# A change to a kernel

A Trainium2 kernel in raw Bass. Each change is traced through the code before it is run; then its result is given, and at the end why.

## The inputs

From the reference program:

~~~python
D_MODEL = 1024
BATCH = 1
SEQ = 512
DEPTH = 1
GRID_W = 64
CTX_LEN = 256
RET_HEADS = 4
RET_W = D_MODEL // 2
RET_HEAD_DIM = RET_W // RET_HEADS
MLSTM_HEADS = 4
MLSTM_W = D_MODEL // 2
MLSTM_HEAD_DIM = MLSTM_W // MLSTM_HEADS
MIX_W = RET_W + MLSTM_W
GATE_COLS = 4 * MLSTM_HEADS
IN_COLS = 4 * RET_W + 4 * MLSTM_W + GATE_COLS
CONV_W = 3
CHUNK = 128
ROPE_BASE = 10000.0
N_EXPERTS = 64
TOP_K = 8
N_GROUPS = 8
TOPK_GROUPS = 4
EXPERT_FF = 256
SHARED_FF = 256
ROUTED_SCALE = 2.5
EXPERT_BLOCK = 128
N_MOD = 6
EPS = 1e-6
kernel_name = 'hybrid_retention_mlstm_moe_dit_block'
_drawn_inputs = setup_inputs
def setup_inputs(seed: int = 0) -> dict:
    key = jax.random.key(seed)
    ks = jax.random.split(key, 24)
    f32 = jnp.float32
    def nrm(k, shape, scale):
        return jax.random.normal(k, shape, f32) * scale
    D = D_MODEL
    decay_base = jnp.asarray(np.log(-np.log(1.0 - 2.0 ** (-5.0 - np.arange(RET_HEADS)))), dtype=f32)
    fb = jnp.linspace(3.0, 6.0, MLSTM_HEADS, dtype=f32)
    zb = jnp.zeros((MLSTM_HEADS,), f32)
    gate_base = jnp.stack([zb, fb, zb, fb])
    return {
        'x': nrm(ks[0], (BATCH, SEQ, D), 1.0),
        'c': nrm(ks[1], (BATCH, D), 1.0),
        'ctx': nrm(ks[2], (BATCH, CTX_LEN, D), 1.0),
        'c_ctx': nrm(ks[3], (D,), 1.0),
        'w_mod': nrm(ks[4], (DEPTH, D, N_MOD * D), D ** -0.5),
        'b_mod': nrm(ks[5], (DEPTH, N_MOD * D), 0.02),
        'norm_g': 1.0 + nrm(ks[6], (DEPTH, 4, D), 0.05),
        'w_in': nrm(ks[7], (DEPTH, D, IN_COLS), D ** -0.5),
        'ret_log_decay': decay_base[None, None, :] + nrm(ks[8], (DEPTH, 2, RET_HEADS), 0.1),
        'ret_norm_g': 1.0 + nrm(ks[9], (DEPTH, RET_W), 0.05),
        'mlstm_conv_w': nrm(ks[10], (DEPTH, CONV_W, 2 * MLSTM_W), CONV_W ** -0.5),
        'mlstm_conv_b': nrm(ks[11], (DEPTH, 2 * MLSTM_W), 0.02),
        'mlstm_gate_b': gate_base[None] + nrm(ks[12], (DEPTH, 4, MLSTM_HEADS), 0.1),
        'mlstm_norm_g': 1.0 + nrm(ks[13], (DEPTH, MLSTM_W), 0.05),
        'w_out': nrm(ks[14], (DEPTH, MIX_W, D), MIX_W ** -0.5),
        'w_router': nrm(ks[15], (DEPTH, D, N_EXPERTS), D ** -0.5),
        'router_bias': nrm(ks[16], (DEPTH, N_EXPERTS), 0.01),
        'w_gate': nrm(ks[17], (DEPTH, N_EXPERTS, D, EXPERT_FF), D ** -0.5),
        'w_up': nrm(ks[18], (DEPTH, N_EXPERTS, D, EXPERT_FF), D ** -0.5),
        'w_down': nrm(ks[19], (DEPTH, N_EXPERTS, EXPERT_FF, D), EXPERT_FF ** -0.5),
        'ws_gate': nrm(ks[20], (DEPTH, D, SHARED_FF), D ** -0.5),
        'ws_up': nrm(ks[21], (DEPTH, D, SHARED_FF), D ** -0.5),
        'ws_down': nrm(ks[22], (DEPTH, SHARED_FF, D), SHARED_FF ** -0.5),
    }
def setup_inputs(seed=0):
    import zlib
    import numpy as np
    out = dict(_drawn_inputs(seed))
    spreads = {}
    factors = {'mlstm_conv_b': 6.794}
    for name, (base, spread) in spreads.items():
        noise = np.random.default_rng([zlib.crc32(name.encode()), seed]).standard_normal(out[name].shape)
        drawn = base * np.exp(spread * noise) if base else spread * noise
        out[name] = jnp.asarray(drawn.astype(out[name].dtype))
    for name, factor in factors.items():
        out[name] = (out[name] * factor).astype(out[name].dtype)
    return out
~~~

## The kernel

This version passes the check below. Parts that the changes do not touch are left out, as marked.

~~~python
from contextlib import ExitStack
import numpy as np
import concourse.bass as bass
from concourse import mybir
F32 = mybir.dt.float32
I32 = mybir.dt.int32
U32 = mybir.dt.uint32
ALU = mybir.AluOpType
ACT = mybir.ActivationFunctionType
AX = mybir.AxisListType
P = 128
D = 1024
KD = D // P
# ... lines 14 to 20 left out
NE, TOPK, NG = 64, 8, 8
FF = 256
# ... lines 23 to 26 left out
U = 3
MAX_BLOCKS = NE + SEQ * TOPK // P - 1
ITERS = -(-MAX_BLOCKS // U)
LIST = U * ITERS + 4
CODES = NE + 1
LEVELS = SEQ // P
SMALL = P // 2
TRASH = SEQ
CONST = {}
_at = 0
for _name, _n in [("ident", P), ("iota", P), ("iota64", P), ("ones", P), ("le", P), ("lt", P), ("relp", P), ("reln", P),
                  ("negf", P), ("negb", P), ("ge", P), ("p", 1), ("rp", 1), ("p1", 1), ("rp1", 1),
                  ("trash", 1), ("half", 1), ("slot", 1), ("tok1", TL), ("eps", 1), ("sel", H * P), ("cos", TL * 64), ("sin", TL * 64)]:
# ... lines 40 to 42 left out
def constants():
# ... lines 44 to 66 left out
    put("slot", p % U * 3)
# ... lines 68 to 106 left out
NSLOT = 3
NBANK = 6
def build(nc, t, out, upto=5):
    ctx = ExitStack()
    with ctx:
        def sb(name, shape, dt=F32):
            return ctx.enter_context(nc.sbuf_tensor(name, shape, dt))
        def sem(name):
            return ctx.enter_context(nc.semaphore(name))
# ... lines 116 to 118 left out
        CT = sb("CT", [P, NCONST])
# ... lines 120 to 141 left out
        WCOL = sb("WCOL", [P, U, 1])
        TOK = sb("TOK", [P, U, 1])
        RHS = sb("RHS", [P, U, TL, 3])
        PS = ctx.enter_context(nc.psum_tensor("PS", [P, 8, 512], F32))
# ... lines 146 to 189 left out
        ld_const, ld_vec, ld_x, ld_xc, ld_wg = (sem(n) for n in ("ld_const", "ld_vec", "ld_x", "ld_xc", "ld_wg"))
        slab_ld = [sem(f"slab_ld{s}") for s in range(NSLOT)]
        ps_full = sem("ps_full")
        ps_free = [sem(f"ps_free{b}") for b in range(NBANK)]
        cc_ok, ss_ok, std_ok, xn_ok, moda_ok, silu_ok, rope_own = (sem(n) for n in (
            "cc_ok", "ss_ok", "std_ok", "xn_ok", "moda_ok", "silu_ok", "rope_own"))
        ld_small, rarg_ok, rdec_ok, em_ok, em_used = (sem(n) for n in (
            "ld_small", "rarg_ok", "rdec_ok", "em_ok", "em_used"))
        ms_st = [sem(f"ms_st{i}") for i in range(2)]
        dve_own, act_own, pool_own = (sem(n) for n in ("dve_own", "act_own", "pool_own"))
# ... lines 200 to 210 left out
        with nc.Block() as block:
            @block.sync
            def _(sp):
# ... lines 214 to 220 left out
                for n in range(SLABS):
                    slot = n % NSLOT
# ... lines 223 to 232 left out
                    sp.dma_start(slab[slot], src).then_inc(slab_ld[slot], 16)
# ... lines 234 to 239 left out
            def _(act):
# ... lines 241 to 265 left out
                for n, (what, _, i) in enumerate(jobs):
                    bank = n % NBANK
                    full = PS[:, bank, :]
                    if what == "vec":
                        evacuated(act, n)
                        nc.scalar.activation(CC[:, :, :].rearrange("p s k -> p (s k)"), VECT[:, 0:16], ACT.Silu).then_inc(cc_ok, 1)
# ... lines 272 to 277 left out
                    if what in ("mk", "mkc", "mq"):
                        evacuated(act, n)
                        dst = {"mk": MKT[:, i, :], "mkc": MKTC[:, i, :], "mq": MQT[:, i, :]}[what]
                        nc.scalar.activation(dst, ACC[:, n_silu % 2, 0:(CTX if what == "mkc" else SEQ)], ACT.Silu).then_inc(silu_ok, 1)
# ... lines 282 to 284 left out
                    if what == "mod1":
                        ins = nc.scalar.copy(MODROW[:, i * 512:(i + 1) * 512], PS[0:2, bank, :])
# ... lines 287 to 290 left out
                    elif what == "gate":
                        ins = nc.scalar.copy(GT[:, :, :].rearrange("p c n -> p (c n)"), full[:, 0:96])
                    elif what in ("mv", "rv", "rk"):
                        lat, cx = {"mv": (MV, MVC), "rv": (RV, RVC), "rk": (RK, RKC)}[what]
                        dst = lat[:, i] if i < TL else cx[:, i - TL]
                        ins = nc.scalar.copy(dst[:, :, 0:HD], full.rearrange("p (h d) -> p h d", h=H))
                    elif what == "mkT":
                        dst = MK[:, i] if i < TL else MKC[:, i - TL]
                        ins = nc.scalar.copy(dst, full.rearrange("p (h d) -> p h d", h=H))
                    elif what in ("rkT", "rqT"):
                        dst = (RKT if what == "rkT" else RQT)[:, :, i * P:(i + 1) * P]
                        ins = nc.scalar.copy(dst, full.rearrange("p (h d) -> p h d", h=H))
                    elif what == "rg":
                        ins = nc.scalar.activation(RG[:, i, :], full, ACT.Silu)
                    elif what == "mo":
                        ins = nc.scalar.activation(MO[:, i, :], full, ACT.Sigmoid)
                    elif what == "mod2":
                        if i >= 2:
                            act.wait_ge(ms_st[i % 2], 16 * (i // 2))
                        ins = nc.scalar.copy(ACC[0:1, i % 2, :], full[0:1, :])
                    ins.then_inc(ps_free[bank], 1)
# ... lines 312 to 317 left out
            def _(dve):
# ... lines 319 to 345 left out
                for n, (what, _, i) in enumerate(jobs):
                    bank = n % NBANK
                    full = PS[:, bank, :]
                    if what == "vec":
                        dve.wait_ge(ps_full, n + 1)
                        nc.vector.tensor_copy(VECT[:, :], full[:, 0:72]).then_inc(ps_free[bank], 1)
                        evacuated(dve, n)
                    elif what == "modT":
# ... lines 354 to 357 left out
                        nc.vector.tensor_tensor(MM[:, :, :], mt, bmod, ALU.add).then_inc(ps_free[bank], 1)
# ... lines 359 to 361 left out
                    elif what in ("mk", "mkc", "mq"):
# ... lines 363 to 371 left out
                        nc.vector.scalar_tensor_tensor(out=acc[:, 0:N - 1], in0=full[:, 1:N], scalar=w[2], in1=acc[:, 0:N - 1],
                                                       op0=ALU.mult, op1=ALU.add).then_inc(ps_free[bank], 1)
                        n_conv += 1
                    elif what == "rq" or what == "rk" and i < TL:
# ... lines 376 to 390 left out
                        nc.vector.tensor_tensor(dst[:, :, 64:128], a[:, :, 1, :], b[:, :, 1, :], ALU.add).then_inc(ps_free[bank], 1)
# ... lines 392 to 394 left out
            def _(pe):
                pe.wait_ge(ld_const, 16)
                pe.wait_ge(ld_vec, 16 * 6)
                for n, (what, s, i) in enumerate(jobs):
                    bank = n % NBANK
                    full = PS[:, bank, :]
                    if n >= NBANK:
                        pe.wait_ge(ps_free[bank], n // NBANK)
# ... lines 403 to 496 left out
        ld_gb, gT_full, gT_out, rows_ok, nl_ok, exp_ok, tt_ok, tt_zero = (sem(n) for n in (
            "ld_gb", "gT_full", "gT_out", "rows_ok", "nl_ok", "exp_ok", "tt_ok", "tt_zero"))
        col_full, col_ok, dpb_full, dpb_ok = (sem(n) for n in ("col_full", "col_ok", "dpb_full", "dpb_ok"))
        r_sc, r_out, r_in, r_st, m_qk, m_a, m_num, m_in, m_st = (sem("pe_" + n) for n in (
            "r_sc", "r_out", "r_in", "r_st", "m_qk", "m_a", "m_num", "m_in", "m_st"))
        pt_ok, or_ok, s_ok, z_ok, pt2_ok, nd_ok, c_ok, om_ok = (sem("dve_" + n) for n in (
            "pt", "or", "s", "z", "pt2", "nd", "c", "om"))
        ro_ok, kd_ok, e_ok, kw_ok, ti_ok = (sem("act_" + n) for n in ("ro", "kd", "e", "kw", "ti"))
        with nc.Block() as block:
# ... lines 506 to 513 left out
            def _(act):
                for g in range(CHUNKS):
                    pos = TC + g if g < TL else g - TL
                    act.wait_ge(gT_full, g + 1)
                    nc.scalar.copy(GR[:, :, pos * P:(pos + 1) * P],
# ... lines 519 to 524 left out
                nc.scalar.copy(TTd[0:4], AR).then_inc(exp_ok, 1)
# ... lines 526 to 530 left out
                for n in range(UNITS):
# ... lines 532 to 547 left out
                    if n in KINDS["intra"]:
                        act.wait_ge(r_out, upto_unit("intra", n))
                        nc.scalar.copy(OR[:, c], PS[:, 1, :].rearrange("p (h n) -> p h n", h=H)).then_inc(ro_ok, 1)
# ... lines 551 to 797 left out
        BLF = pr(19456, 6 * LIST, 1).rearrange("p (a n) -> p a n", a=6)
        ld_wo, ld_wr, ld_sh, ld_bc, ld_fold, ld_gain, ld_rb = (sem("ld_" + n) for n in ("wo", "wr", "sh", "bc", "fold", "gain", "rb"))
        gated, bn_ok, sd_ok, yn_ok, yT_full, yT_out, z_full, z_out, sq_ok, x1_ok, sq2_ok, hp_ok, h_st, h_st2, hT_full, hT_out = (sem("c_" + n) for n in (
            "gated", "bn", "sd", "yn", "yTf", "yTo", "zf", "zo", "sq", "x1", "sq2", "hp", "hst", "hst2", "hTf", "hTo"))
        r_full, sc_ok, sg_full, su_full, ss_silu, hid_ok, sT_full, sT_out, sd_full, sd_out, y_st, zero_ok = (sem("c_" + n) for n in (
            "rf", "sc", "sgf", "suf", "silu", "hid", "sTf", "sTo", "sdf", "sdo", "yst", "zero"))
        y_st2 = sem("c_yst2")
        sc_done = sem("sc_done")
        msk_ok, rank_full, cnt_full, cmp_in, cmp_ok, list_full, pend_full, bl_ok = (sem("c_" + n) for n in (
# ... lines 807 to 834 left out
        with nc.Block() as block:
# ... lines 836 to 858 left out
            def _(pool):
# ... lines 860 to 864 left out
                for lo in (0, SMALL):
                    pool.dma_start(y_dram[TRASH + lo:TRASH + lo + SMALL, :], ZERO[lo:lo + SMALL]).then_inc(sc_done, 16)
                pool.wait_ge(sc_done, 32)
            @block.scalar
            def _(act):
                def norm_std(i, dst, src_ss):
                    return nc.scalar.activation(dst, src_ss, ACT.Sqrt, bias=const("eps"), scale=1.0 / D)
                def mixed(i):
# ... lines 873 to 877 left out
                    nc.scalar.copy(YT.rearrange("p (b k) n -> p b (k n)", b=2), PS[:, 0:2, :]).then_inc(yT_out, 1)
                def residual(i):
# ... lines 880 to 887 left out
                    nc.scalar.copy(HT2[:, :, i * P:(i + 1) * P], PS[:, 4:6, :].rearrange("p b (k n) -> p (b k) n", n=P)).then_inc(hT_out, 1)
# ... lines 889 to 895 left out
                for i in range(TL):
# ... lines 897 to 899 left out
                    nc.scalar.activation(SHS[:, i % 2], PS[:, 0, 0:FF], ACT.Silu).then_inc(ss_silu, 1)
                    act.wait_ge(sT_full, i + 1)
                    nc.scalar.copy(SHT[:, i % 2], PS[:, 4, 0:FF].rearrange("p (c n) -> p c n", c=2)).then_inc(sT_out, 1)
# ... lines 903 to 905 left out
                    nc.scalar.copy(SHY[:, i % 2, 0:512], PS[:, 2, :]).then_inc(sd_out, 1)
                    nc.scalar.copy(SHY[:, i % 2, 512:1024], PS[:, 3, :]).then_inc(sd_out, 1)
            @block.vector
            def _(dve):
# ... lines 910 to 969 left out
                for i in range(TL):
# ... lines 971 to 974 left out
                    nc.vector.tensor_tensor(SHH[:, i % 2].rearrange("p (c n) -> p n c", c=2), SHS[:, i % 2].rearrange("p (n c) -> p n c", c=2),
                                            PS[:, 1, 0:FF].rearrange("p (n c) -> p n c", c=2), ALU.mult).then_inc(hid_ok, 1)
# ... lines 977 to 1003 left out
                code, expert, small, slot, level, full = (BLF[:, m, :] for m in range(6))
# ... lines 1005 to 1007 left out
                nc.vector.tensor_scalar(expert, e_j, float(NE - 1), None, ALU.min)
                nc.vector.tensor_copy(slot, slot_j)
                o(nc.vector.scalar_tensor_tensor(out=full, in0=level, scalar=float(-P), in1=n_j, op0=ALU.mult, op1=ALU.add))
                o(nc.vector.tensor_scalar(small, full, float(SMALL), None, ALU.is_le))
# ... lines 1012 to 1021 left out
            def _(pe):
# ... lines 1023 to 1051 left out
                def shared(i):
                    pe.wait_ge(hT_out, i + 1)
                    pe.wait_ge(ld_sh, 48)
                    if i == 0:
                        pe.wait_ge(yT_out, TL)
                    else:
                        pe.wait_ge(hid_ok, i)
                    for bank, w, done in ((0, SHG, sg_full), (1, SHU, su_full)):
                        for k in range(KD):
                            last = nc.tensor.matmul(PS[:, bank, 0:FF], HT2[:, k, i * P:(i + 1) * P], w[:, k, :], start=k == 0, stop=k == KD - 1)
                        last.then_inc(done, 1)
                def shared_down(i):
                    pe.wait_ge(hid_ok, i + 1)
                    if i == 0:
                        pe.wait_ge(hT_out, TL)
                        pe.wait_ge(x1_ok, TL)
                    else:
                        pe.wait_ge(sT_out, i)
                        pe.wait_ge(sd_out, 2 * i)
                    for c in range(2):
                        last = nc.tensor.transpose(PS[:, 4, c * P:(c + 1) * P], SHH[:, i % 2, c * P:(c + 1) * P], ident)
                    last.then_inc(sT_full, 1)
                    pe.wait_ge(sT_out, i + 1)
                    for half in range(2):
                        for c in range(2):
                            last = nc.tensor.matmul(PS[:, 2 + half, :], SHT[:, i % 2, c, :], SHD[:, c, half * 512:(half + 1) * 512], start=c == 0, stop=c == 1)
                    last.then_inc(sd_full, 1)
                transpose_y(0)
                project_y(0)
                for i in range(1, TL):
                    if i > 1:
                        transpose_h(i - 2)
                        router(i - 2)
                    transpose_y(i)
                    project_y(i)
                transpose_h(2)
                router(2)
                transpose_h(3)
                router(3)
                for i in range(TL):
                    shared(i)
                    shared_down(i)
                pe.wait_ge(msk_ok, TL)
                for i in range(TL):
                    out_i = PS[:, 6, 256 + i * NE:256 + (i + 1) * NE]
                    for j in range(i + 1):
                        last = nc.tensor.matmul(out_i, const("lt" if j == i else "ones"), MSK[:, j], start=j == 0, stop=j == i)
                last.then_inc(rank_full, 1)
                for i in range(TL):
                    last = nc.tensor.matmul(PS[0:NE, 7, 0:1], MSK[:, i], const("ones")[:, 0:1], start=i == 0, stop=i == TL - 1)
                last.then_inc(cnt_full, 1)
                pe.wait_ge(cmp_in, LEVELS - 1)
                nc.tensor.matmul(PS[0:NE, 7, 1:2], const("le", NE)[:, 0:NE], CNT[0:NE, 0:1], start=True, stop=True).then_inc(pend_full, 1)
                pe.wait_ge(cmp_ok, 1)
                nc.tensor.matmul(PS[0:1, 7, 2:2 + LIST], const("ones", NE)[:, 0:1], CMP[0:NE, :], start=True, stop=True)
                nc.tensor.matmul(PS[0:1, 7, 2 + LIST:2 + 2 * LIST], CNT[0:NE, 0:1], CMP[0:NE, :], start=True, stop=True)
                nc.tensor.matmul(PS[0:1, 7, 2 + 2 * LIST:2 + 3 * LIST], NTOK[0:NE, 0:1], CMP2[0:NE, :], start=True, stop=True)
                nc.tensor.matmul(PS[0:1, 7, 2 + 3 * LIST:2 + 4 * LIST], const("slot", NE), CMP2[0:NE, :], start=True, stop=True)
                nc.tensor.matmul(PS[0:1, 7, 2 + 4 * LIST:3 + 4 * LIST], CNT[0:NE, 0:1], const("ones", NE)[:, 0:1], start=True, stop=True)
                nc.tensor.matmul(PS[0:1, 7, 3 + 4 * LIST:4 + 4 * LIST + NE], CNT[0:NE, 0:1], const("lt", NE)[:, 0:NE + 1], start=True, stop=True).then_inc(list_full, 1)
        if upto == 3:
            return
        XB = pr(0, 1024 * U).rearrange("p (u n) -> p u n", u=U)
        XBT = pr(3072, 1024 * U).rearrange("p (u k n) -> p u k n", u=U, k=KD)
        YB = pr(6144, 1024 * U).rearrange("p (u n) -> p u n", u=U)
        OH = pr(9216, 512).rearrange("p (t n) -> p t n", t=TL)
        SG = pr(14336, FF * U).rearrange("p (u n) -> p u n", u=U)
        HB = pr(15104, FF * U).rearrange("p (u n) -> p u n", u=U)
        HBT = pr(15872, FF * U).rearrange("p (u n) -> p u n", u=U)
        EQ = pr(16640, U)
        EQ2 = pr(16644, U)
        WSLOT = RING.rearrange("p (s n) -> p s n", n=2048)
        weights = [("w_gate", 0, "e (p k) n -> e p (k n)", KD), ("w_up", 2048, "e (p k) n -> e p (k n)", KD),
                   ("w_down", 4096, "e (k p) n -> e p k n", 2)]
        w_src = [t[name][0].rearrange(how, k=k) for name, _, how, k in weights]
        y_half = y_dram.rearrange("r (s n) -> (r s) n", s=2)
        CODE, EXPERT, SMALLS, SLOT, BEFORE1 = (m * LIST for m in range(5))
        def entry(eng, what, j, hi):
            return eng.value_load(BLI[0:1, bass.ds(j + what, 1)], min_val=0, max_val=hi)
        w_ld = [[sem(f"{name}_ld{u}") for u in range(U)] for name, *_ in weights]
# ... lines 1132 to 1143 stand in the diff
        with nc.Block() as block:
            @block.sync
            def _(sp):
                def load(m, e, u):
                    dst, src = ring(u * 6144 + weights[m][1], 2048), w_src[m][bass.ds(e, 1)]
                    if m < 2:
                        src = src.rearrange("e p n -> (e p) n")
                    else:
                        dst, src = dst.rearrange("p (k n) -> p k n", k=2), src.rearrange("e p k n -> (e p) k n")
                    sp.dma_start(dst, src).then_inc(w_ld[m][u], 16)
                def gu_complete(u, count):
                    for m in range(2):
                        sp.wait_ge(w_ld[m][u], count)
                    sp.sem_inc(gu_arrived, 1)
                def down_complete(u, count):
                    sp.wait_ge(w_ld[2][u], count)
                    sp.sem_inc(down_arrived, 1)
                def blocks_before(e):
                    return sp.snap(sp.value_load(BLI[0:1, bass.ds(e + BEFORE1, 1)], min_val=1, max_val=MAX_BLOCKS + 1))
                def step(e, u, count):
                    gu_done, down_done = blocks_before(e - 2), blocks_before(e - 3)
                    sp.wait_ge(gu_full, gu_done)
                    for m in range(2):
                        load(m, e, u)
                    sp.wait_ge(y_full, down_done)
                    load(2, e - 1, (u - 1) % U)
                    gu_complete((u - 1) % U, count)
                    down_complete((u - 2) % U, count if u != 1 else count + (-16))
                for u in range(U):
                    for m in range(3 if u < U - 1 else 2):
                        load(m, u, u)
                for u in range(U - 1):
                    gu_complete(u, 16)
                down_complete(0, 16)
                with sp.Fori(1, NE // U) as i:
                    for u in range(U):
                        step(i * U + u, u, i * 16 + (16 if u else 0))
                step(NE - 1, 0, 16 * ((NE - 2) // U + 1))
                sp.wait_ge(y_full, blocks_before(NE - U))
                load(2, NE - 1, 0)
                gu_complete(0, 16 * ((NE - 1) // U + 1))
                down_complete(2, 16 * ((NE - 2) // U + 1))
                down_complete(0, 16 * ((NE - 1) // U + 1))
            @block.gpsimd
            def _(pool):
                def gather(j, u, v):
                    small = pool.snap(entry(pool, SMALLS, j, 1))
                    pool.wait_ge(idx_ok, v)
                    pool.sem_inc(gather_go, 1)
                    with pool.If(small > 0):
                        nc.gpsimd.indirect_dma_start(
                            out=XB[0:SMALL, u], out_offset=None, in_=h_dram,
                            in_offset=bass.IndirectOffsetOnAxis(ap=IDX[0:SMALL, u, 0:1], axis=0)).then_inc(x_ld[u], 16)
                    with pool.Else():
                        nc.gpsimd.indirect_dma_start(
                            out=XB[:, u], out_offset=None, in_=h_dram,
                            in_offset=bass.IndirectOffsetOnAxis(ap=IDX[:, u, 0:1], axis=0)).then_inc(x_ld[u], 16)
                for u in range(U):
                    gather(u, u, u + 1)
                pool.wait_ge(xT_full, 1)
                gather(U, 0, U + 1)
                n_rounds = rounds(pool)
                with pool.Fori(0, ITERS) as i:
                    with pool.If(i < n_rounds):
                        for u in range(U):
                            pool.wait_ge(xT_full, i * U + (u + 2))
                            gather(i * U + (u + 4), (u + 1) % U, i * U + (u + 5))
                            small = pool.snap(entry(pool, SMALLS, i * U + u, 1))
                            pool.wait_ge(y_act, i * U + (u + 2))
                            pool.wait_ge(y_dve, i * U + (u + 1))
                            pool.wait_ge(sidx_ok, i * U + (u + 1))
                            pool.wait_ge(sc_done, i * (16 * U) + 16 * (u + 2))
                            pool.sem_inc(scatter_go, 1)
                            with pool.If(small > 0):
                                nc.gpsimd.indirect_dma_start(
                                    out=y_half, out_offset=bass.IndirectOffsetOnAxis(ap=IDX[:, u, 2:3], axis=0),
                                    in_=YB[:, u, 0:512], in_offset=None, compute_op=ALU.add).then_inc(sc_done, 16)
                            with pool.Else():
                                nc.gpsimd.indirect_dma_start(
                                    out=y_dram, out_offset=bass.IndirectOffsetOnAxis(ap=IDX[:, u, 1:2], axis=0),
                                    in_=YB[:, u], in_offset=None, compute_op=ALU.add).then_inc(sc_done, 16)
                        pool.sem_inc(scatter_go, 1)
                pool.wait_ge(sc_done, n_rounds * (16 * U) + 32)
                pool.wait_ge(x_ld[U - 1], n_rounds * 16 + 16)
# ... lines 1228 to 1240 stand in the diff
                        ins = nc.scalar.copy(XBT[:, u, half * 4:half * 4 + 4, :], PS[:, 2 + half, :].rearrange("p (k n) -> p k n", k=4))
# ... lines 1242 to 1263 stand in the diff
                    code = entry(dve, CODE, j, CODES * LEVELS - 1)
                    nc.vector.tensor_copy(RHS[:, u, :, 0:2], RWLc[:, :, bass.ds(code, 1), :].rearrange("p t c w -> p t (c w)")).then_inc(rhs_ok, 1)
                    small = entry(dve, SMALLS, j, 1)
                    slots = CT[:, bass.ds(small * P + CONST["iota"][0], P)]
                    dve.wait_ge(rhs_ok, v)
                    for c in range(TL):
                        ins = nc.vector.tensor_scalar(OH[:, c], slots, RHS[:, u, c, 0:1], None, ALU.is_equal)
                    ins.then_inc(oh_ok, 1)
                def indices(u, v):
                    dve.wait_ge(idx_full, v)
                    nc.vector.tensor_scalar(IDX[:, u, 0:1], PS[:, 5, 1:2], 1.0, 0.0, ALU.subtract, ALU.max)
                    nc.vector.tensor_copy(WCOL[:, u], PS[:, 5, 0:1])
                    nc.vector.tensor_copy(TOK[:, u], PS[:, 5, 1:2]).then_inc(idx_ok, 1)
                def scatter_index(u, v):
                    dve.wait_ge(idx_ok, v)
                    nc.vector.tensor_scalar(EQ[:, u:u + 1], TOK[:, u], 0.0, const("trash"), ALU.is_equal, ALU.mult).then_inc(eq_ok, 1)
                    dve.wait_ge(eq_ok, v + v + (-1))
                    nc.vector.tensor_scalar(EQ2[:, u:u + 1], EQ[:, u:u + 1], 2.0, const("half"), ALU.mult, ALU.add).then_inc(eq_ok, 1)
                    nc.vector.tensor_scalar(IDX[:, u, 1:2], TOK[:, u], 1.0, EQ[:, u:u + 1], ALU.subtract, ALU.add)
# ... lines 1283 to 1302 stand in the diff
                n_rounds = rounds(dve)
# ... lines 1304 to 1328 stand in the diff
                    if not first:
                        pe.wait_ge(idx_ok, v + (-1))
                    pe.wait_ge(oh_ok, v)
                    for c in range(TL):
                        last = nc.tensor.matmul(PS[:, 5, 0:2], OH[:, c], RHS[:, u, c, 1:3], start=c == 0, stop=c == TL - 1)
                    last.then_inc(idx_full, 1)
                def transpose_x(u, arrived):
                    pe.wait_ge(x_ld[u], arrived)
                    for k in range(KD):
                        last = nc.tensor.transpose(PS[:, 2 + k // 4, (k % 4) * P:(k % 4 + 1) * P], XB[:, u, k * P:(k + 1) * P], ident)
                    last.then_inc(xT_full, 1)
# ... lines 1340 to 1346 stand in the diff
                    for c in range(2):
                        for half in range(2):
                            last = nc.tensor.matmul(PS[half * SMALL:(half + 1) * SMALL, 6, :], HBT[:, u, c * SMALL:(c + 1) * SMALL],
                                                    WSLOT[:, 3 * s + 2, c * 1024 + half * 512:c * 1024 + (half + 1) * 512], start=c == 0, stop=c == 1)
                    last.then_inc(y_full, 1)
                def by_slot(slot, products, u):
                    with pe.If(slot < 1):
                        products(u, 0)
                    with pe.Else():
                        with pe.If(slot < 4):
# ... lines 1357 to 1366 stand in the diff
                        by_slot(slot, gate_up_small, u)
                    with pe.Else():
                        pe.wait_ge(xT_out, v)
                        for k in range(KD):
                            last = nc.tensor.matmul(PS[:, 0, :], XBT[:, u, k, :], WSLOT[:, bass.ds(slot, 2), k * FF:(k + 1) * FF],
                                                    start=k == 0, stop=k == KD - 1)
                        last.then_inc(gu_full, 1)
                pe.sem_inc(gu_full, 1)
                pe.sem_inc(y_full, 1)
# ... lines 1376 to 1393 stand in the diff
                                for c in range(2):
# ... lines 1395 to 1401 stand in the diff
                                pe.wait_ge(h2T_out, i * U + (u + 1))
                                by_slot(slot, down_small, u)
                            with pe.Else():
                                pe.wait_ge(h2T_out, i * U + (u + 1))
                                for half in range(2):
                                    for c in range(2):
                                        last = nc.tensor.matmul(PS[:, 6 + half, :], HBT[:, u, c * P:(c + 1) * P],
# ... lines 1409 to 1415 stand in the diff
        TB2 = pr(0, 2 * D).rearrange("p (b n) -> p b n", b=2)
        RF = pr(2 * D, 2 * TL).rearrange("p (t n) -> p t n", n=2)
        yl_ld = [sem(f"yl_ld{i}") for i in range(TL)]
        fin_sq, fin_sd, fin_ok, out_st = (sem(n) for n in ("fin_sq", "fin_sd", "fin_ok", "out_st"))
        with nc.Block() as block:
            @block.sync
            def _(sp):
                for i in range(TL):
                    sp.dma_start(YL[:, i], y_dram[i * P:(i + 1) * P, :]).then_inc(yl_ld[i], 16)
                for i in range(TL):
                    sp.wait_ge(fin_ok, i + 1)
                    sp.dma_start(out[0, i * P:(i + 1) * P, :], X[:, i]).then_inc(out_st, 16)
                sp.wait_ge(out_st, 16 * TL)
            @block.scalar
            def _(act):
                for i in range(TL):
                    act.wait_ge(yl_ld[i], 16)
                    if i >= 2:
                        act.wait_ge(fin_ok, i - 1)
                    nc.scalar.activation(TB2[:, i % 2], YL[:, i], ACT.Square, accum_out=RF[:, i, 0:1]).then_inc(fin_sq, 1)
                    act.wait_ge(fin_sq, i + 1)
                    nc.scalar.activation(RF[:, i, 1:2], RF[:, i, 0:1], ACT.Sqrt, bias=const("eps"), scale=1.0 / D).then_inc(fin_sd, 1)
            @block.vector
            def _(dve):
                for i in range(TL):
                    dve.wait_ge(fin_sd, i + 1)
                    own(dve, dve_own, dve_n, nc.vector.reciprocal(RF[:, i, 1:2], RF[:, i, 1:2]))
                    own(dve, dve_own, dve_n, nc.vector.scalar_tensor_tensor(out=TB2[:, i % 2], in0=YL[:, i], scalar=RF[:, i, 1:2], in1=BC[:, 3],
                                                                            op0=ALU.mult, op1=ALU.mult))
                    nc.vector.tensor_tensor(X[:, i], X[:, i], TB2[:, i % 2], ALU.add).then_inc(fin_ok, 1)
NAMES = ["x", "c", "ctx", "c_ctx", "w_mod", "b_mod", "norm_g", "w_in", "ret_log_decay", "ret_norm_g", "mlstm_conv_w",
         "mlstm_conv_b", "mlstm_gate_b", "mlstm_norm_g", "w_out", "w_router", "router_bias", "w_gate", "w_up", "w_down",
         "ws_gate", "ws_up", "ws_down"]
def kernel(**inputs):
    import numpy as _np
    import concourse.bacc as _bacc
    from concourse import mybir as _mybir
    from concourse.bass_utils import run_bass_kernel_spmd as _run
    nc = _bacc.Bacc("TRN2", target_bir_lowering=False, num_devices=1)
    arrays, args = {}, {}
    for name in NAMES + ["consts"]:
        a = constants() if name == "consts" else _np.ascontiguousarray(inputs[name])
        arrays[f"in_{name}"] = a
        args[name] = nc.dram_tensor(f"in_{name}", a.shape, _mybir.dt.from_np(a.dtype), kind="ExternalInput").ap()
    out = nc.dram_tensor("out_0", (1, SEQ, D), F32, kind="ExternalOutput").ap()
    build(nc, args, out)
    r = _run(nc, [arrays], core_ids=[0])
    return r.results[0]["out_0"]
~~~

## The check

Each version is built for the chip and then run in the instruction-level simulator with its race detector on. The run must end, and the outputs must be finite and agree with the reference within bounds. A version can fail by a data race, a semaphore race, a deadlock, NaN or inf, wrong values, a read of memory that it has not written, or a refusal by the build. The simulator fills memory that was never written with NaN and refuses most reads of bytes that still belong to an earlier tile. The race detector takes semaphore waits and drains, with what follows from them, as order. Queue order serves between TensorE's matmuls and transposes, except in the row-tile case below; on another engine it does not order a compute instruction's write after an earlier compute instruction's read, whatever the distance. It also counts as data races, when nothing orders them, two engines on one PSUM bank and 32-partition quadrant, reads included; two matmuls from different row tiles of one tiling mode into one bank and quadrant; and two Pool instructions in which different Q7 cores both read or both write the same 16 partitions, the cores being counted from each operand's start partition. A wait on an engine's compute instruction covers its earlier compute instructions. Most reads of SBUF or PSUM bytes last written under another tensor's name are refused, padding included.

## Change 1, to the kernel above

~~~diff
--- before.py
+++ after.py
@@ -1132,12 +1132,11 @@
         x_ld = [sem(f"x_ld{u}") for u in range(U)]
         gu_full = sem("e_guf")
         gu_arrived, down_arrived = sem("gu_arrived"), sem("down_arrived")
-        act_round, dve_round, pe_round = (sem(n + "_round") for n in ("act", "dve", "pe"))
         rhs_ok, oh_ok, idx_full, eq_ok, idx_ok, xT_full, xT_out = (sem("e_" + n) for n in (
             "rhs", "oh", "idxf", "eq", "idx", "xTf", "xTo"))
         silu2_ok, hid2_ok, h2T_full, h2T_out, y_full, y_act, y_dve = (sem("e_" + n) for n in (
             "silu", "hid", "hTf", "hTo", "yf", "yact", "ydve"))
-        sidx_ok = sem("e_sidx")
+        sidx_ok, cleared = sem("e_sidx"), sem("cleared")
         gather_go, scatter_go = sem("gather_go"), sem("scatter_go")
         def rounds(eng):
             return eng.snap(eng.value_load(BLI[0:1, 4 * LIST + NE + 1:4 * LIST + NE + 2], min_val=1, max_val=ITERS))
@@ -1228,13 +1227,9 @@
                 pool.wait_ge(x_ld[0], n_rounds * 16 + 32)
             @block.scalar
             def _(act):
-                def silu(j, u, v):
-                    small = act.snap(entry(act, SMALLS, j, 1))
+                def silu(u, v):
                     act.wait_ge(gu_full, v + 1)
-                    with act.If(small > 0):
-                        nc.scalar.activation(SG[:, u, 0:P], PS[:, 0, 0:P], ACT.Silu).then_inc(silu2_ok, 1)
-                    with act.Else():
-                        nc.scalar.activation(SG[:, u], PS[:, 0, 0:FF], ACT.Silu).then_inc(silu2_ok, 1)
+                    nc.scalar.activation(SG[:, u], PS[:, 0, 0:FF], ACT.Silu).then_inc(silu2_ok, 1)
                 def xT_evacuate(u, v):
                     act.wait_ge(xT_full, v)
                     for half in range(2):
@@ -1242,22 +1237,17 @@
                     ins.then_inc(xT_out, 1)
                 act.sem_inc(y_act, 1)
                 xT_evacuate(0, 1)
-                silu(0, 0, 1)
+                silu(0, 1)
                 xT_evacuate(1, 2)
                 n_rounds = rounds(act)
                 with act.Fori(0, ITERS) as i:
                     with act.If(i < n_rounds):
                         for u in range(U):
-                            silu(i * U + (u + 1), (u + 1) % U, i * U + (u + 2))
+                            silu((u + 1) % U, i * U + (u + 2))
                             xT_evacuate((u + 2) % U, i * U + (u + 3))
-                            small = act.snap(entry(act, SMALLS, i * U + u, 1))
                             act.wait_ge(sc_done, i * (16 * U) + 16 * (u + 1))
                             act.wait_ge(y_full, i * U + (u + 2))
-                            with act.If(small > 0):
-                                nc.scalar.copy(YB[:, u, 0:512], PS[:, 6, :]).then_inc(y_act, 1)
-                            with act.Else():
-                                nc.scalar.copy(YB[:, u, 0:512], PS[:, 6, :]).then_inc(y_act, 1)
-                        act.sem_inc(act_round, 1)
+                            nc.scalar.copy(YB[:, u, 0:512], PS[:, 6, :]).then_inc(y_act, 1)
             @block.vector
             def _(dve):
                 def one_hot(j, u, v):
@@ -1283,20 +1273,17 @@
                     dve.wait_ge(eq_ok, v + v)
                     nc.vector.tensor_scalar(IDX[:, u, 2:3], TOK[:, u], 2.0, EQ2[:, u:u + 1], ALU.mult, ALU.add).then_inc(sidx_ok, 1)
                     dve.wait_ge(sidx_ok, v)
-                def hidden(j, u, v):
-                    small = dve.snap(entry(dve, SMALLS, j, 1))
-                    with dve.If(small > 0):
-                        dve.wait_ge(silu2_ok, v)
-                        nc.vector.scalar_tensor_tensor(out=HB[:, u, 0:P], in0=SG[:, u, 0:P], scalar=WCOL[:, u], in1=PS[:, 0, P:2 * P],
-                                                       op0=ALU.mult, op1=ALU.mult).then_inc(hid2_ok, 1)
-                    with dve.Else():
-                        dve.wait_ge(silu2_ok, v)
-                        nc.vector.scalar_tensor_tensor(out=HB[:, u], in0=SG[:, u], scalar=WCOL[:, u], in1=PS[:, 0, FF:2 * FF],
-                                                       op0=ALU.mult, op1=ALU.mult).then_inc(hid2_ok, 1)
+                def hidden(u, v):
+                    dve.wait_ge(silu2_ok, v)
+                    nc.vector.scalar_tensor_tensor(out=HB[:, u], in0=SG[:, u], scalar=WCOL[:, u], in1=PS[:, 0, FF:2 * FF],
+                                                   op0=ALU.mult, op1=ALU.mult).then_inc(hid2_ok, 1)
+                for bank in (0, 4, 7):
+                    ins = nc.vector.memset(PS[:, bank, :], 0.0)
+                ins.then_inc(cleared, 1)
                 for u in range(U):
                     one_hot(u, u, u + 1)
                     indices(u, u + 1)
-                hidden(0, 0, 1)
+                hidden(0, 1)
                 scatter_index(0, 1)
                 one_hot(U, 0, U + 1)
                 indices(0, U + 1)
@@ -1304,25 +1291,16 @@
                 with dve.Fori(0, ITERS) as i:
                     with dve.If(i < n_rounds):
                         for u in range(U):
-                            small = dve.snap(entry(dve, SMALLS, i * U + u, 1))
                             ahead = (u + 1) % U
                             one_hot(i * U + (u + 4), ahead, i * U + (u + 5))
-                            with dve.If(small > 0):
-                                dve.wait_ge(h2T_full, i * U + (u + 1))
-                                nc.vector.tensor_copy(HBT[:, u, 0:P], PS[:, 4, 0:P]).then_inc(h2T_out, 1)
-                            with dve.Else():
-                                dve.wait_ge(h2T_full, i * U + (u + 1))
-                                nc.vector.tensor_copy(HBT[:, u], PS[:, 4, 0:FF]).then_inc(h2T_out, 1)
-                            hidden(i * U + (u + 1), (u + 1) % U, i * U + (u + 2))
+                            dve.wait_ge(h2T_full, i * U + (u + 1))
+                            nc.vector.tensor_copy(HBT[:, u], PS[:, 4, 0:FF]).then_inc(h2T_out, 1)
+                            hidden(ahead, i * U + (u + 2))
                             dve.wait_ge(sc_done, i * (16 * U) + 16 * (u + 1))
                             scatter_index(ahead, i * U + (u + 2))
+                            dve.wait_ge(y_full, i * U + (u + 2))
+                            nc.vector.tensor_copy(YB[:, u, 512:1024], PS[:, 7, :]).then_inc(y_dve, 1)
                             indices(ahead, i * U + (u + 5))
-                            with dve.If(small > 0):
-                                dve.sem_inc(y_dve, 1)
-                            with dve.Else():
-                                dve.wait_ge(y_full, i * U + (u + 2))
-                                nc.vector.tensor_copy(YB[:, u, 512:1024], PS[:, 7, :]).then_inc(y_dve, 1)
-                        dve.sem_inc(dve_round, 1)
             @block.tensor
             def _(pe):
                 def slots(u, v, first=False):
@@ -1340,7 +1318,8 @@
                 def gate_up_small(u, s):
                     for k in range(KD):
                         for c in range(2):
-                            last = nc.tensor.matmul(PS[c * SMALL:(c + 1) * SMALL, 0, 0:FF], XBT[:, u, k, 0:SMALL],
+                            out_c = PS[c * SMALL:(c + 1) * SMALL, 0, :].rearrange("p (m n) -> p m n", m=2)[:, :, 0:P]
+                            last = nc.tensor.matmul(out_c, XBT[:, u, k, 0:SMALL],
                                                     WSLOT[:, 3 * s:3 * s + 2, k * FF + c * P:k * FF + (c + 1) * P], start=k == 0, stop=k == KD - 1)
                     last.then_inc(gu_full, 1)
                 def down_small(u, s):
@@ -1357,10 +1336,9 @@
                             products(u, 1)
                         with pe.Else():
                             products(u, 2)
-                def gate_up(j, u, v):
-                    small = pe.snap(entry(pe, SMALLS, j, 1))
-                    slot = pe.snap(entry(pe, SLOT, j, 3 * (U - 1)))
-                    expert = pe.snap(entry(pe, EXPERT, j, NE - 1))
+                def of_block(j):
+                    return pe.snap(entry(pe, SMALLS, j, 1)), pe.snap(entry(pe, SLOT, j, 3 * (U - 1))), pe.snap(entry(pe, EXPERT, j, NE - 1))
+                def gate_up(small, slot, expert, u, v):
                     pe.wait_ge(gu_arrived, expert + 1)
                     with pe.If(small > 0):
                         pe.wait_ge(xT_out, v)
@@ -1376,18 +1354,18 @@
                 for u in range(U):
                     slots(u, u + 1, first=u == 0)
                 transpose_x(0, 16)
-                gate_up(0, 0, 1)
+                pe.wait_ge(cleared, 1)
+                gate_up(*of_block(0), 0, 1)
                 transpose_x(1, 16)
                 slots(0, U + 1)
                 n_rounds = rounds(pe)
                 with pe.Fori(0, ITERS) as i:
                     with pe.If(i < n_rounds):
+                        after = of_block(i * U)
                         for u in range(U):
-                            small = pe.snap(entry(pe, SMALLS, i * U + u, 1))
-                            slot = pe.snap(entry(pe, SLOT, i * U + u, 3 * (U - 1)))
-                            expert = pe.snap(entry(pe, EXPERT, i * U + u, NE - 1))
+                            (small, slot, expert), after = after, of_block(i * U + (u + 1))
                             pe.wait_ge(hid2_ok, i * U + (u + 1))
-                            gate_up(i * U + (u + 1), (u + 1) % U, i * U + (u + 2))
+                            gate_up(*after, (u + 1) % U, i * U + (u + 2))
                             with pe.If(small > 0):
                                 nc.tensor.transpose(PS[:, 4, 0:P], HB[:, u, 0:P], ident).then_inc(h2T_full, 1)
                             with pe.Else():
@@ -1395,7 +1373,6 @@
                                     last = nc.tensor.transpose(PS[:, 4, c * P:(c + 1) * P], HB[:, u, c * P:(c + 1) * P], ident)
                                 last.then_inc(h2T_full, 1)
                             transpose_x((u + 2) % U, i * 16 + (32 if u else 16))
-                            slots((u + 1) % U, i * U + (u + 5))
                             pe.wait_ge(down_arrived, expert + 1)
                             pe.wait_ge(y_act, i * U + (u + 1))
                             with pe.If(small > 0):
@@ -1409,7 +1386,7 @@
                                                                 WSLOT[:, bass.ds(slot + 2, 1), c * 1024 + half * 512:c * 1024 + (half + 1) * 512],
                                                                 start=c == 0, stop=c == 1)
                                 last.then_inc(y_full, 1)
-                        pe.sem_inc(pe_round, 1)
+                            slots((u + 1) % U, i * U + (u + 5))
         if upto == 4:
             return
         YL = ring(0, TL * D).rearrange("p (t n) -> p t n", t=TL)
~~~

### Trace

1. Hunks, in order.
 - Semaphores: `act_round`, `dve_round`, `pe_round` go; `cleared` is added.
 - ACT: `silu` always covers `PS[:, 0, 0:FF]` into `SG[:, u]`; the `YB[:, u, 0:512]` copy loses its If.
 - DVE prologue: `hidden` always covers 256 columns; banks 0, 4 and 7 are memset, with `cleared` on the last.
 - DVE loop: the `HBT` copy is always full; the `YB[:, u, 512:1024]` copy from bank 7 is unconditional and moves ahead of `indices`.
 - PE: `gate_up_small` writes columns 0:128 and 256:384 of bank 0; block entries are carried in `after`; `wait_ge(cleared, 1)` is added; `slots` moves behind the down product.

2. Small layout. `PS[c*64:(c+1)*64, 0, :]` is [64, 512], rearranged to [64, 2, 256] and cut to [64, 2, 128]. The moving operand `WSLOT[:, 3*s:3*s+2, ...128 columns]` is [128, 2, 128], so both count 256 and the output stays in one bank. Gate lands at 0:128 and up at 256:384. `hidden` pairs `SG[:, u]` column n with bank column 256+n, so columns 0:128 of `HB` hold the old small result. The transpose of `HB[:, u, 0:P]` and `HBT[:, u, c*64...]` in `down_small` read only those. Values agree.

3. Is accumulation broken by the strided output? At k=0, c=0 clears bank 0 over partitions 0-63 and c=1 over 64-127. These are different quadrants, and the Trainium skill's PSUM page says the clear covers bank × quadrants written. k=1..7 address the same columns, whose bits are set. The skipped columns keep their data with bits clear, and that page says they stay readable. The older `rank_full` groups in bank 6 also reopen with `start` beside finished columns, consistent with this.

4. Who writes the extra columns read in a small block? Bank 0 columns 128:256 and 384:512, bank 4 columns 128:256 and all of bank 7 hold memset zeros or an earlier full block's results, all under the name `PS`. They are finite. `SG`, `HB` and `HBT` are then written whole, and the extra halves of `HB`, `HBT` and `YB` are not used by the small branch or the half-row scatter. NaN has no source there.

5. Order of the memsets. PE touches banks 5, 2 and 3 before `pe.wait_ge(cleared, 1)`, and bank 0 only after it. A wait on the last memset covers the two before it. DVE reads bank 4 after `h2T_full` and bank 7 after `y_full`, both PE increments behind that wait; ACT reads bank 0 after `gu_full`. Against the previous phase, the memsets come behind the boundary between two `nc.Block()`s; that boundary's code is not printed. An fp32 memset into PSUM is legal on VectorE.

6. Bank 0 in the loop, block j = i*U+u. PE waits `hid2_ok` ≥ j+1 before `gate_up` of j+1, so `hidden(j)` has finished, and it waited `silu2_ok`. ACT and DVE therefore never share the bank with each other or with PE. The first trip: `gu_full` starts at 1, becomes 2 after block 0, and `silu(0, 1)` waits for 2.

7. Bank 7 is now read by DVE on every block. Can PE's next full down overwrite it early? That down waits `down_arrived`, `y_act` and, inside each branch, `h2T_out` ≥ j+1. The instruction giving `h2T_out` j+1 is DVE's copy in trip j, behind the trip j-1 bank 7 copy, and a wait on an engine's compute instruction covers its earlier compute instructions. Closed by `pe.wait_ge(h2T_out, i * U + (u + 1))`.

8. `YB[:, u, 512:1024]` written in trip j was last scattered by block j-3. DVE has waited `sc_done` ≥ 16*(j+1). With 32 counted beforehand, that means j-1 scatters, blocks 0..j-2. For j=3 the wait is 64: two scatters are done beyond the 32, blocks 0 and 1, and block 0 is the one needed. Pool waits 16*(j+2) before each scatter, so only one is in flight and the count is not ambiguous. Pool waits `y_dve` ≥ j+1, exactly the copy's increment.

9. WAR on DVE through `indices(ahead, j+5)`: it rewrites `WCOL[:, ahead]` and `TOK[:, ahead]`, which `hidden(j+1)` and `scatter_index(j+1)` have just read. Queue order is no cover. `scatter_index` ends with `dve.wait_ge(sidx_ok, v)`, v = j+2, on an instruction behind all of those reads. The moved copy sits after that wait and does not disturb it. `IDX[:, ahead, 0:1]` was read by gather j+1, whose `x_ld` PE saw before the `slots` that gives `idx_full`.

10. Does the double move deadlock? Trip j on DVE: one_hot(j+4), `HBT` j, hidden(j+1), scatter_index(j+1), wait `y_full` j+2, copy, wait `idx_full` j+5. Trip j on PE: `hid2_ok` j+1, gate_up j+1, transpose j, transpose_x j+2, down j, slots for j+4. Down j needs `h2T_out` j+1, already given in the trip, and `y_act` j+1 from ACT's previous trip (1 at the start for j=0). Slots needs `oh_ok` j+5, given at the trip's head, and `idx_ok` j+4, from the previous trip. DVE's `sc_done` wait needs scatter j-2, which needs gather j+2, `idx_ok` j+3, from DVE trip j-2. Nothing points forward.

11. First trip, j=0: prologue indices reach `idx_ok` 4; slots v=5 waits 4. Gather 4 waits `xT_full` 2 and `idx_ok` 5; transpose_x(2) waits `x_ld[2]` ≥ 16 from the prologue gather. A middle trip, j=4 (i=1, u=1): transpose_x slot 0 waits 48, the third gather into slot 0 (blocks 0, 3, 6), and gather 6 ran in Pool trip 2. Last trip: slots and indices still match Pool's gather in number, as Pool's closing `x_ld` waits expect.

12. `SP` weights: `gu_full` and `y_full` increments keep their order and count; moving `slots` changes neither. In PE, gate_up j+1 still precedes down j.

13. Bank 5: `slots` j+4 waits `idx_ok` j+4, so DVE's reads are over. `OH` and `RHS` rewritten by one_hot in trip j+1 come behind `indices` in trip j, which waited `idx_full` j+5, the product that read `OH`; the product that read this `RHS` slot is earlier on PE.

14. Slots of three: `SG`, `HB` and `HBT` full writes. `SG[(j+1)%3]` was read by hidden(j-2), before `hid2_ok` j+1. `HB[(j+1)%3]` was read by the transpose of j-2, earlier on PE than the gate_up that leads to `silu2_ok`. `HBT[u]` was read by down j-3, before `h2T_full` j+1. Bank 4's rewrite follows `h2T_out` j, waited in down j-1.

15. `of_block`: u=0 takes entry i*U, then i*U+1; u=2 takes i*U+3, at most U*ITERS, inside `LIST`. Two sets of three values are live, as before, and fewer loads are made. The removed `*_round` semaphores have increments but no wait in the printed code, and the three loop bodies now end in real instructions. Builder limits on registers are not printed.

16. Weighing. The riskiest new access is DVE's unconditional read of bank 7 beside PE's next full down; the `h2T_out` wait closes it. The second is the stale PSUM half, closed by the memsets and `cleared`. Remaining doubt lies in the builder's treatment of the carried values and in the unseen Block boundary. The forecast is that the version will pass.

Verdict before the run: it passes the check (chance of passing: 88 in 100).

### Result

The version passed the check.

## Why change 1 passed

A near version read memory that it had not written, or went out of bounds:

~~~text
RuntimeError: Attempt to read data for psum tensor PS (id: 1) accessed memory that's partially uninitialized
~~~

From that version to this one:

~~~diff
--- before.py
+++ after.py
@@ -1137,5 +1137,5 @@
         silu2_ok, hid2_ok, h2T_full, h2T_out, y_full, y_act, y_dve = (sem("e_" + n) for n in (
             "silu", "hid", "hTf", "hTo", "yf", "yact", "ydve"))
-        sidx_ok = sem("e_sidx")
+        sidx_ok, cleared = sem("e_sidx"), sem("cleared")
         gather_go, scatter_go = sem("gather_go"), sem("scatter_go")
         def rounds(eng):
@@ -1278,4 +1278,7 @@
                     nc.vector.scalar_tensor_tensor(out=HB[:, u], in0=SG[:, u], scalar=WCOL[:, u], in1=PS[:, 0, FF:2 * FF],
                                                    op0=ALU.mult, op1=ALU.mult).then_inc(hid2_ok, 1)
+                for bank in (0, 4, 7):
+                    ins = nc.vector.memset(PS[:, bank, :], 0.0)
+                ins.then_inc(cleared, 1)
                 for u in range(U):
                     one_hot(u, u, u + 1)
@@ -1352,4 +1355,5 @@
                     slots(u, u + 1, first=u == 0)
                 transpose_x(0, 16)
+                pe.wait_ge(cleared, 1)
                 gate_up(*of_block(0), 0, 1)
                 transpose_x(1, 16)
~~~

The riskiest spot is the set of reads widened for small blocks. ACT now reads `PS[:, 0, 0:FF]`, and DVE reads `PS[:, 0, FF:2 * FF]`, `PS[:, 4, 0:FF]` and all of `PS[:, 7, :]` for every block. A small block's matmuls and transpose fill only part of banks 0 and 4, and nothing of bank 7.

The line that keeps this right is `nc.vector.memset(PS[:, bank, :], 0.0)` over `(0, 4, 7)`, with `ins.then_inc(cleared, 1)` and `pe.wait_ge(cleared, 1)` ahead of the first `gate_up`.

The near version lacks exactly these lines and stopped on a read of `PS` that was "partially uninitialized". The message names neither bank nor instruction, but the lines that differ write only banks 0, 4 and 7, and in this phase only these widened reads read those banks.

The deciding rule comes from the check, which fails a read of memory that the kernel has not written: every byte that such a widened ACT or DVE read covers must have been written. The skill's PSUM page adds that a `first_mm` matmul clears bits and not data, so the zeros stay readable in columns that the strided `out_c` skips. The extra halves never reach the result: the small branch uses only `HB[:, u, 0:P]`, `HBT` up to column 128 and `YB[:, u, 0:512]`.

The trace in hindsight. The forecast was right. Step 4 decided it: it lists the bank columns that a small block leaves unwritten and closes them with the memsets; step 5 supplies the order through `cleared`. Recounted: in step 8, at j=3 the wait is 64, which is 32 plus two scatters; in step 11, `transpose_x` waits 48 at j=4 for blocks 0, 3 and 6. Step 16 ranks the bank 7 overwrite above the stale columns, while the near run shows never-written bytes of `PS` as the fault actually met. Step 5 rested on the unprinted Block boundary and step 15 on unprinted register limits; for this build and simulation the result settles both doubts. How the chip behaves was not run.

To carry over. When a branch for small blocks is dropped and the full-width PSUM read serves both cases, list the columns the small matmuls leave unwritten, and find an initial write of them that is ordered before the first such matmul and read.
